# A change to a kernel

A Trainium2 kernel in Tile. Each change is traced through the code before it is run; then its result is given, and at the end why.

## The inputs

From the reference program:

~~~python
D_MODEL = 2048
BATCH = 1
SEQ = 1024
DEPTH = 1
D_MIX = D_MODEL
CONV_K = 4
S5_WIDTH = D_MIX // 4
S5_GROUP = 16
S5_NGROUPS = S5_WIDTH // S5_GROUP
S5_STATE = 64
S5_DT_MIN = 1e-3
S5_DT_MAX = 1e-1
ML_HEADS = 4
ML_DV = 192
ML_DQK = ML_DV // 2
ML_WIDTH = ML_HEADS * ML_DV
ML_QK_DIM = ML_HEADS * ML_DQK
ML_CHUNK = 64
SSD_WIDTH = D_MIX - S5_WIDTH - ML_WIDTH
SSD_HEADDIM = 64
SSD_HEADS = SSD_WIDTH // SSD_HEADDIM
SSD_GROUPS = 4
SSD_RATIO = SSD_HEADS // SSD_GROUPS
SSD_STATE = 128
SSD_CHUNK = 128
SSD_CONV_DIM = SSD_WIDTH + 2 * SSD_GROUPS * SSD_STATE
SSD_DT_MIN = 1e-3
SSD_DT_MAX = 1e-1
IN_SIZES = (S5_WIDTH, S5_WIDTH,
            2 * ML_QK_DIM, ML_WIDTH,
            ML_HEADS, ML_HEADS, ML_WIDTH,
            ML_WIDTH,
            SSD_CONV_DIM, SSD_HEADS, SSD_WIDTH)
N_IN = sum(IN_SIZES)
DEEPNORM_ALPHA = (2.0 * DEPTH) ** 0.25
DEEPNORM_BETA = (8.0 * DEPTH) ** -0.25
EPS = 1e-5
kernel_name = 'hybrid_s5_mlstm_ssd_parallel_heads'
~~~

The reference program's inputs, by name, type and shape:

~~~text
x: float32 [1, 1024, 2048]
w_in: float32 [1, 2048, 6676]
w_out: float32 [1, 2048, 2048]
ln_g: float32 [1, 2048]
ln_b: float32 [1, 2048]
s5_lambda_re: float32 [1, 32, 64]
s5_lambda_im: float32 [1, 32, 64]
s5_log_step: float32 [1, 32]
s5_b_re: float32 [1, 32, 64, 16]
s5_b_im: float32 [1, 32, 64, 16]
s5_c_re: float32 [1, 32, 16, 64]
s5_c_im: float32 [1, 32, 16, 64]
s5_d: float32 [1, 512]
s5_w_glu: float32 [1, 512, 512]
s5_b_glu: float32 [1, 512]
ml_conv_w: float32 [1, 4, 768]
ml_conv_b: float32 [1, 768]
ml_i_bias: float32 [1, 4]
ml_f_bias: float32 [1, 4]
ml_norm_g: float32 [1, 768]
ssd_conv_w: float32 [1, 4, 1792]
ssd_conv_b: float32 [1, 1792]
ssd_dt_bias: float32 [1, 12]
ssd_a_log: float32 [1, 12]
ssd_d: float32 [1, 12]
ssd_norm_g: float32 [1, 768]
~~~

## The kernel

This version passes the check below. Parts that the changes do not touch are left out, as marked.

~~~python
from contextlib import ExitStack, nullcontext
import concourse.bass as bass
import concourse.tile as tile
from concourse import mybir
from concourse.masks import make_identity
from concourse._compat import with_exitstack
F32 = mybir.dt.float32
F32R = mybir.dt.float32r
BF16 = mybir.dt.bfloat16
I32 = mybir.dt.int32
AF = mybir.ActivationFunctionType
ALU = mybir.AluOpType
PSUM = bass.MemoryType.PSUM
DRAM = bass.MemoryType.DRAM
P = 128
L = 1024
D = 2048
HT = 512
NK = 16
EPS = 1e-5
ALPHA = 2.0 ** 0.25
# ... lines 22 to 28 stand in the diff
    _COLS[_k] = (NCOL, _w)
    NCOL += _w
@with_exitstack
def hybrid_trunk(ctx: ExitStack, tc: tile.TileContext, a: dict, out: bass.AP, dbg=None):
    nc = tc.nc
    pe, act, dve, pool, sync = nc.tensor, nc.scalar, nc.vector, nc.gpsimd, nc.sync
    cp = ctx.enter_context(tc.tile_pool(name="cp", bufs=1))
# ... lines 36 to 43 stand in the diff
    if dbg is not None:
        mixT = dbg
    else:
        mixT = dr.tile([D, L], F32, name="mixT", tag="mixT")
    def gt(name, shape=(P, HT), dtype=F32):
        return gp.tile(list(shape), dtype, name=name, tag="g")
    def pm(name):
        return mx.tile([P, HT], F32, name=name, tag="mx")
    ident = cp.tile([P, P], F32, name="ident")
    make_identity(nc, ident)
    tri = cp.tile([P, P], F32, name="tri")
# ... lines 55 to 66 left out
    cols = cp.tile([P, NCOL], F32, name="cols")
    def col(nm, shape=None):
# ... lines 69 to 73 left out
    cw_s, cb_s = col("ssd_conv_w", 14), col("ssd_conv_b")
    cw_q, cb_q = col("ml_conv_w", 6), col("ml_conv_b")
    d_col, sg_col, mg_col = col("ssd_d"), col("ssd_norm_g"), col("ml_norm_g")
    bglu = col("s5_b_glu")
    def late_constants():
        sync.dma_start(out=cols, in_=a["cols"])
        sync.dma_start(out=gbias, in_=a["gate_bias"].partition_broadcast(P))
        sync.dma_start(out=nega, in_=a["ssd_a_log"].partition_broadcast(P))
        yield
        act.activation(out=nega, in_=nega, func=AF.Exp)
        dve.tensor_scalar_mul(nega, nega, -1.0)
        yield
    halo_s = cp.tile([P, 14, 3], F32, name="halo_s")
# ... lines 87 to 98 stand in the diff
        t = gt(nm, (np_, HT))
        sync.dma_start(out=t, in_=rowd[h][row].partition_broadcast(np_))
        return t
    s5d = {}
# ... lines 103 to 108 stand in the diff
        def __init__(self):
            self.q, self.acc = [], 0.0
        def add(self, gen, rate=1.0):
            self.q.append((gen, rate))
        def tick(self):
            if not self.q:
                return
            self.acc += self.q[0][1]
            while self.acc >= 1.0 and self.q:
# ... lines 118 to 123 stand in the diff
                    pass
            self.q, self.acc = [], 0.0
    bg = Background()
    warm = gt("warm", dtype=BF16)
    dve.memset(warm, 0.0)
    wps = mx.tile([P, HT], F32, name="warmp", tag="mx")
    for _ in range(NWARM):
        pe.matmul(wps, lhsT=warm[:, 0:P], rhs=warm, start=True, stop=True)
    def split(raw, th, tl):
        act.copy(out=th, in_=raw)
        dve.tensor_sub(out=tl, in0=raw, in1=th.bitcast(F32))
    class Tokens:
        def __init__(self, src, nm, early=False):
            self.src, self.nm, self.h, self.l, self.early = src, nm, [], [], early
        def load(self, kk):
            assert kk == len(self.h)
# ... lines 140 to 146 stand in the diff
            split(r, th, tl)
            self.h.append(th)
            self.l.append(tl)
        def load_early(self, kk):
            th = xp.tile([P, 2, HT], F32R, name=f"{self.nm}h{kk}", tag="xh")
            tl = xp.tile([P, 2, HT], F32R, name=f"{self.nm}l{kk}", tag="xl")
            if kk == 0:
                W.begin()
            for i in range(2):
                r = gt(f"{self.nm}r{kk}{i}")
                sync.dma_start(out=r, in_=self.src(kk)[:, i])
                split(r, th[:, i], tl[:, i])
                if kk == 0:
# ... lines 160 to 192 stand in the diff
            sync.dma_start(out=r[:, i], in_=src[:, i])
            split(r[:, i], th[:, i], tl[:, i])
        def next(self, ahead=True):
            if not self.ready:
                self.emit()
            t = self.ready.pop(0)
            if ahead and not self.ready and self.at < len(self.plan):
                self.emit()
            return t
    W = Weights()
    def plan_c(t):
        W.plan += [(a["w_c"][t, u], (P, 8, P)) for u in range(2)]
    def plan_t(src, N):
        W.plan += [(src[u], (P, 2, N)) for u in range(8)]
    def proj_c(X, nm):
        ps = pj.tile([P, HT], F32, name=nm + "p", tag="pj")
        for u in range(2):
            wh, wl = W.next()
            for k in range(8):
                K = u * 8 + k
                x_h, x_l = X.h[K // 2][:, K % 2, :], X.l[K // 2][:, K % 2, :]
                pe.matmul(ps, lhsT=wh[:, k, :], rhs=x_h, start=(K == 0), stop=False)
                pe.matmul(ps, lhsT=wh[:, k, :], rhs=x_l, start=False, stop=False)
                pe.matmul(ps, lhsT=wl[:, k, :], rhs=x_h, start=False, stop=(K == 15))
            if u == 0:
                bg.tick()
        return ps
    def proj_pair(X, N, nm, evac, toks, lead):
        ps = {t: pj.tile([P, HT], F32, name=f"{nm}p{t}", tag="pj") for t in toks}
        units = []
        for i in range(8 + lead):
            if i < 8:
                units.append(W.next())
            for t, u in ((toks[0], i), (toks[1], i - lead)):
                if not 0 <= u < 8:
                    continue
                wh, wl = units[u]
                for k in range(2):
                    s_h, s_l = X.h[u][:, k, t * P:(t + 1) * P], X.l[u][:, k, t * P:(t + 1) * P]
                    o = ps[t][:, :N]
                    K = 2 * u + k
# ... lines 234 to 240 left out
    def proj_t(X, N, nm, evac, toks=(0, 1, 2, 3), before=None, after=None):
        ps = {t: pj.tile([P, HT], F32, name=f"{nm}p{t}", tag="pj") for t in toks}
        for u in range(8):
            if before is not None:
                before(u)
            wh, wl = W.next()
            if u in (0, 7):
                order = [(t, k) for t in toks for k in range(2)]
            else:
                order = [(t, k) for k in range(2) for t in toks]
            for t, k in order:
                K = 2 * u + k
                s_h, s_l = X.h[u][:, k, t * P:(t + 1) * P], X.l[u][:, k, t * P:(t + 1) * P]
                o = ps[t][:, :N]
                pe.matmul(o, lhsT=s_h, rhs=wh[:, k, :], start=(K == 0), stop=False)
                pe.matmul(o, lhsT=s_h, rhs=wl[:, k, :], start=False, stop=False)
                pe.matmul(o, lhsT=s_l, rhs=wh[:, k, :], start=False, stop=(K == 15))
                if K == 15:
                    evac(t, ps[t])
            if after is not None:
                after(u)
            bg.tick()
    def conv(ps, halo, cw, cb, t, dest, nm):
        stg = sp.tile([P, 3 + HT], F32, name=nm + "st", tag="cst")
        act.copy(out=stg[:, 3:], in_=ps)
        pool.tensor_copy(out=stg[:, 0:3], in_=halo[:, t, :])
        pool.tensor_copy(out=halo[:, t, :], in_=stg[:, HT:HT + 3])
        c = gt(nm + "cv")
        dve.tensor_scalar(out=c, in0=stg[:, 0:HT], scalar1=cw[:, t, 0:1], scalar2=cb[:, t:t + 1], op0=ALU.mult, op1=ALU.add)
        for j in range(1, 4):
            dve.scalar_tensor_tensor(out=c, in0=stg[:, j:j + HT], scalar=cw[:, t, j:j + 1], in1=c, op0=ALU.mult, op1=ALU.add)
        act.activation(out=dest, in_=c, func=AF.Silu)
    def gates(h, G):
# ... lines 274 to 289 left out
        DT = sp.tile([P, 4, 12], F32, name=n + "DT", tag="DT")
        LC = gt(n + "LC", (P, 4, 68))
# ... lines 292 to 299 left out
        ps = pm(n + "cs")
        pe.matmul(ps[:, :144], lhsT=tri, rhs=LC[:, :, 0:36], start=True, stop=True)
        NC = sp.tile([P, 4, 36], F32, name=n + "NC", tag="NC")
# ... lines 303 to 307 left out
        act.copy(out=ac, in_=pr[0:12, :])
        sync.dma_start(out=rowd[h][0:12], in_=ac)
        b = gt(n + "b", (4, HT))
        act.copy(out=b, in_=pr[32:36, :])
        pt = pm(n + "t")
        for c in range(4):
            pe.transpose(pt[0:68, c * P:(c + 1) * P], LC[:, c, :], ident)
        lf = gt(n + "lf", (4, HT))
        act.copy(out=lf, in_=pt[32:36, :])
        ir = gt(n + "ir", (4, HT))
        act.copy(out=ir, in_=pt[64:68, :])
        return NC, b, lf, ir
    def ssd_super(h, sgp, tiles, DT, NC, ys):
        n = f"s{h}{sgp}"
        xs, BT, CT = tiles[0:3], tiles[3:5], tiles[5:7]
# ... lines 323 to 348 left out
        def fetch(k):
            pbs[k] = spread(h, 6 * sgp + k, n + f"A{k}")
# ... lines 351 to 372 left out
        def states(gg):
# ... lines 374 to 377 left out
            for c in range(4):
# ... lines 379 to 385 left out
                else:
                    for r in range(3):
                        sl = slice(64 * r, 64 * r + 64)
# ... lines 389 to 391 left out
        def ypair(t):
            y = pm(n + f"y{t}")
            ks = (2 * t, 2 * t + 1)
            for c in range(4):
                sl = slice(c * P, (c + 1) * P)
                for q, k in enumerate(ks):
                    pe.matmul(y[64 * q:64 * q + 64, sl], lhsT=dtx[:, c, k, :], rhs=Ms[k][:, sl], start=(c == 0), stop=False, skip_group_check=True)
            for c in range(4):
                sl = slice(c * P, (c + 1) * P)
# ... lines 401 to 440 left out
        yield
        yield
        ypair(1)
        yield
# ... lines 445 to 455 stand in the diff
        ps = pm(f"ms{h}")
        pe.matmul(ps, lhsT=ones, rhs=sm, start=True, stop=True)
        rs = gt(f"rs{h}")
        dve.tensor_scalar_add(rs, ps, EPS)
        act.activation(out=rs, in_=rs, func=AF.Sqrt)
        dve.reciprocal(rs, rs)
        yield
        for t in range(6):
            dve.scalar_tensor_tensor(out=yg[t], in0=yg[t], scalar=sg_col[:, t:t + 1], in1=rs, op0=ALU.mult, op1=ALU.mult)
            sync.dma_start(out=mixT[1280 + t * P:1280 + (t + 1) * P, h * HT:(h + 1) * HT], in_=yg[t])
            if t % 2:
                yield
    def ml_gates(h, G, NC, b, lf, ir, res):
# ... lines 469 to 482 left out
        Bj = sp.tile([P, 4, 4], F32, name=n + "Bj", tag="mBj")
        dve.tensor_tensor(out=Bj, in0=G[:, :, 16:20], in1=NC[:, :, 32:36], op=ALU.add)
        yield
        yield
        mt = pm(n + "mt")
        for c in range(4):
            pe.transpose(mt[:, 4 * c:4 * c + 4], m[:, c * P:(c + 1) * P], ident[0:4, 0:4])
        em = sp.tile([P, 16], F32, name=n + "em", tag="mem")
        act.activation(out=em, in_=mt[:, 0:16], func=AF.Exp, scale=-1.0)
        res += [Bj, em]
    def relay(dst, src, t):
        r = t * P
        while r < (t + 1) * P:
            hd = r // 96
# ... lines 497 to 504 stand in the diff
        Dm, qs, Pm, wk = [None] * 4, [None] * 4, [None] * 4, [None] * 4
        sprd = {}
        def fetch(hd):
            sprd[hd] = spread(h, 16 + hd, n + f"A2{hd}", 96), spread(h, 12 + hd, n + f"A{hd}")
        def scores(hd):
            E, Dm[hd] = sprd.pop(hd)
            act.activation(out=E, in_=E, func=AF.Exp)
            for c in range(4):
                sl = slice(c * P, (c + 1) * P)
                dve.scalar_tensor_tensor(out=Dm[hd][:, sl], in0=Dm[hd][:, sl], scalar=Bj[:, c, hd:hd + 1], in1=low, op0=ALU.add, op1=ALU.min)
# ... lines 515 to 518 left out
        def weigh(hd):
            pS = pm(n + f"S{hd}")
            for c in range(4):
                sl = slice(c * P, (c + 1) * P)
# ... lines 523 to 532 left out
        def chunk(c, hd):
            sl = slice(c * P, (c + 1) * P)
            v = vx[:, c, hd, :]
            po = pm(n + f"o{hd}{c}")
            first = h == 0 and c == 0
# ... lines 538 to 571 left out
        for c in range(4):
            for p in range(2):
                pool.tensor_copy(out=den[:, 4 * c + 2 * p:4 * c + 2 * p + 2], in_=hm[c][p][:, :, 192:193].rearrange("p a o -> p (a o)"))
        nd = sp.tile([P, 16], F32, name=n + "nd", tag="mnd")
        dve.scalar_tensor_tensor(out=nd, in0=den, scalar=-1.0, in1=den, op0=ALU.mult, op1=ALU.max)
        dve.tensor_tensor(out=nd, in0=nd, in1=em, op=ALU.max)
        dve.reciprocal(nd, nd)
        t1 = sp.tile([P, 16], F32, name=n + "t1", tag="mt1")
        dve.tensor_mul(out=t1, in0=nd, in1=nd)
        dve.tensor_mul(out=t1, in0=t1, in1=msq)
        dve.tensor_scalar(out=t1, in0=t1, scalar1=1.0 / 192.0, scalar2=EPS, op0=ALU.mult, op1=ALU.add)
        act.activation(out=t1, in_=t1, func=AF.Sqrt)
# ... lines 584 to 598 stand in the diff
            w = 1
            for x_ in shape[1:]:
                w *= x_
# ... lines 602 to 607 left out
            if len(shape) == 3:
                v = v.rearrange("p (x y) -> p x y", x=shape[1])
            return v.bitcast(dtype) if dtype != F32 else v
        mul, add, sub = ALU.mult, ALU.add, ALU.subtract
        MAGIC = 12582912.0
        def ts(o, i, s1, o1, s2=None, o2=None):
# ... lines 614 to 624 left out
        def exp_acc(x, p, wk):
            y, k, f, k1, e, i1 = wk
# ... lines 627 to 649 left out
        for t_, nm in ((b1, "s5_b1"), (b2, "s5_b2"), (c1, "s5_c1"), (c2, "s5_c2")):
# ... lines 651 to 661 left out
        x2, r2 = st((P, 2, 32)), st((P, 2, 32))
        tt(x2[:, 0, :], lre, step, mul)
        ts(x2[:, 1, :], x2[:, 0, :], 8.0, mul)
        exp_acc(x2, r2, [st((P, 2, 32)) for _ in range(5)] + [st((P, 2, 32), I32)])
        dve.tensor_copy(out=rho, in_=r2[:, 1, :])
        yield
        th = st()
        tt(th, lim, step, mul)
        n, y, z, sn, cs = (st() for _ in range(5))
# ... lines 671 to 685 left out
        fl, odd, sg, f2, no = (st() for _ in range(5))
# ... lines 687 to 757 left out
        for _ in range(3):
# ... lines 759 to 791 left out
        act.copy(out=f1[0:64], in_=bfr[0:64])
        act.copy(out=f1[64:128], in_=bfi[64:128])
        act.copy(out=f2_[0:64], in_=bfi[0:64])
        act.copy(out=f2_[64:128], in_=bfr[64:128])
        act.mul(a2[0:64], afi[0:64], -1.0)
        act.copy(out=a2[64:128], in_=afi[64:128])
# ... lines 798 to 817 left out
        for sb in range(8):
            g4 = slice(4 * sb, 4 * sb + 4)
            sh = [P, 4, 8, 16]
# ... lines 821 to 845 left out
    def s5_batch(sb, gT, ctx_):
        n = f"s5m{sb}"
        bt, hf = sb // 2, sb % 2
        def ld(nm):
            t_ = gt(n + nm)
            sync.dma_start(out=t_, in_=s5d[nm][sb])
            return t_
        def ld_half(nm, r0):
            t_ = gt(n + nm)
            for q in (0, 64):
# ... lines 856 to 867 stand in the diff
        for g in range(4):
            pe.transpose(ps[:, g * P:(g + 1) * P], up[:, g * P:(g + 1) * P], ident)
        U = gt(n + "U")
        act.copy(out=U, in_=ps)
# ... lines 872 to 876 left out
        A = pm(n + "b")
# ... lines 878 to 881 left out
        act.copy(out=As[64:128], in_=A[0:64])
# ... lines 883 to 891 left out
        act.copy(out=ws[64:128], in_=w[0:64])
        x1, x2, X = gt(n + "x1"), gt(n + "x2"), gt(n + "X", (P, 4, P))
# ... lines 894 to 900 left out
        K = s5d["K"]
# ... lines 902 to 905 left out
        ps = pm(n + "y")
        for g in range(4):
            sl = slice(g * P, (g + 1) * P)
# ... lines 909 to 927 left out
    def s5_mix(gT):
        for b in range(4):
            gT.append([gt(f"gT{b}{h}") for h in range(2)])
        ctxs = [{} for _ in range(4)]
        gens = [s5_batch(sb, gT, ctxs[sb // 2]) for sb in range(8)]
        live, t = [], 0
        while gens or live:
            if gens and t % 2 == 0:
                live.append(gens.pop(0))
            live = [g for g in live if next(g, live) is not live]
            t += 1
            yield
    def glu_split(h, gT, gs):
        gs += [[], []]
        for k in range(4):
            th, tl = gt(f"ggh{h}{k}", dtype=F32R), gt(f"ggl{h}{k}", dtype=F32R)
            split(gT[k][h], th, tl)
            gs[0].append(th)
            gs[1].append(tl)
            if k % 2:
                yield
    def glu(h, gT, gs):
        gh, gl = gs
        for u in range(2):
            wh, wl = W.next()
            for nn in range(2):
                nb = 2 * u + nn
                ps = pj.tile([P, HT], F32, name=f"glu{h}{nb}", tag="pj")
                for k in range(4):
                    sl = slice(nn * P, nn * P + P)
                    pe.matmul(ps, lhsT=wh[:, k, sl], rhs=gh[k], start=(k == 0), stop=False)
                    pe.matmul(ps, lhsT=wh[:, k, sl], rhs=gl[k], start=False, stop=False)
                    pe.matmul(ps, lhsT=wl[:, k, sl], rhs=gh[k], start=False, stop=(k == 3))
                sg = gt(f"gsg{h}{nb}")
                act.activation(out=sg, in_=ps, func=AF.Sigmoid, bias=bglu[:, nb:nb + 1])
                sz = gt(f"gsz{h}{nb}")
                sync.dma_start(out=sz, in_=s5d["z"][nb * P:(nb + 1) * P, h * HT:(h + 1) * HT])
                dve.tensor_mul(out=sg, in0=sg, in1=gT[nb][h])
# ... lines 966 to 1008 stand in the diff
            act.copy(out=vx[:, t, 0:2, 0:192], in_=ps[:, 20:404].rearrange("p (a b) -> p a b", b=192))
        def ev_b(t, ps):
            act.copy(out=vx[:, t, 2:4, 0:192], in_=ps[:, 0:384].rearrange("p (a b) -> p a b", b=192))
        proj_t(X, 404, f"vga{h}", ev_a)
        DT, LC = gates(h, G)
        cu = []
        def late(u):
            if u == 3:
# ... lines 1017 to 1046 stand in the diff
            ps = proj_c(X, f"qk{h}_{t}")
            dst = gt(f"qk{h}_{t}")
            conv(ps, halo_q, cw_q, cb_q, t, dst, f"qc{h}{t}")
# ... lines 1050 to 1085 stand in the diff
        dve.bn_aggr(out=mv, in_=st[t])
        rs = sp.tile([P, 1], F32, name=f"lrs{h}{t}", tag="lrs")
        dve.tensor_scalar_add(rs, mv[:, 1:2], EPS)
        act.activation(out=rs, in_=rs, func=AF.Sqrt)
        dve.reciprocal(rs, rs)
        return mv, rs
    def layer_norm(h, t, r, st, ready=None):
        mv, rs = ready or ln_stats(h, t, st)
        for nb in range(4):
            o = r[t][nb]
            dve.scalar_tensor_tensor(out=o, in0=o, scalar=mv[:, 0:1], in1=lng[nb], op0=ALU.subtract, op1=ALU.mult)
            dve.scalar_tensor_tensor(out=o, in0=o, scalar=rs, in1=lnb[nb], op0=ALU.mult, op1=ALU.add)
            sync.dma_start(out=out[h * HT + t * P:h * HT + (t + 1) * P, nb * HT:(nb + 1) * HT], in_=o)
            yield
    def outproj(h, X, Xn):
        r = [[None] * 4 for t in range(4)]
        st = [sp.tile([P, 4, 6], F32, name=f"bst{h}{t}", tag=f"bst{t}") for t in range(4)]
        for nb in range(4):
# ... lines 1104 to 1113 left out
            if h == 1 and nb == 3:
# ... lines 1115 to 1118 left out
                bg.add(layer_norm(h, 1, r, st))
                proj_pair(X, HT, f"op{h}{nb}b", ev, (2, 3), 4)
                bg.drain()
                with tc.high_priority():
                    sts = [ln_stats(h, t, st) for t in (2, 3)]
                for t in (2, 3):
                    for _ in layer_norm(h, t, r, st, sts[t - 2]):
                        pass
            else:
                def after(u):
                    if u == 2:
                        residual(range(4))
# ... lines 1131 to 1152 stand in the diff
def _lay_out(inp):
    import numpy as np
    g = {k: np.asarray(v) for k, v in inp.items()}
    r = {}
    x = g["x"][0]
    r["x"] = np.ascontiguousarray(x)
    r["xT"] = np.ascontiguousarray(x.T.reshape(8, 2, P, 2, HT).transpose(3, 0, 2, 1, 4))
    w = g["w_in"][0]
    o = _OFF
    cols = [o["xbc"] + P * t for t in range(14)] + [o["qk"] + P * t for t in range(6)] + [o["sz"] + P * t for t in range(6)] + [o["s5z"] + P * t for t in range(4)]
    r["w_c"] = np.ascontiguousarray(np.stack([w[:, c:c + P].reshape(2, 8, P, P).transpose(0, 2, 1, 3) for c in cols]))
# ... lines 1164 to 1171 stand in the diff
    r["ssd_a_log"] = g["ssd_a_log"][0]
    r["ssd_conv_w"] = np.ascontiguousarray(g["ssd_conv_w"][0].reshape(4, 14, P).transpose(2, 1, 0))
    r["ssd_conv_b"] = np.ascontiguousarray(g["ssd_conv_b"][0].reshape(14, P).T)
    r["ml_conv_w"] = np.ascontiguousarray(g["ml_conv_w"][0].reshape(4, 6, P).transpose(2, 1, 0))
    r["ml_conv_b"] = np.ascontiguousarray(g["ml_conv_b"][0].reshape(6, P).T)
    r["ssd_d_col"] = np.ascontiguousarray(np.repeat(g["ssd_d"][0], 64).reshape(6, P).T)
    r["ssd_norm_g"] = np.ascontiguousarray(g["ssd_norm_g"][0].reshape(6, P).T)
    r["ml_norm_g"] = np.ascontiguousarray(g["ml_norm_g"][0].reshape(6, P).T)
    def dup(v):
        return np.concatenate([v.T, v.T], 0)
    def stack(u, v):
        return np.ascontiguousarray(np.concatenate([u, v], 1).transpose(1, 0, 2))
# ... lines 1184 to 1186 left out
    r["s5_c1"], r["s5_c2"] = stack(cr, ci), stack(ci, cr)
    r["s5_d"] = g["s5_d"][0].reshape(32, 16)
    r["w_glu"] = np.ascontiguousarray(g["s5_w_glu"][0].reshape(4, P, 2, 256).transpose(2, 1, 0, 3))
    cat = {
# ... lines 1191 to 1193 left out
        "s5_b_glu": np.ascontiguousarray(g["s5_b_glu"][0].reshape(4, P).T),
        "s5_lre": dup(g["s5_lambda_re"][0]), "s5_lim": dup(g["s5_lambda_im"][0]),
        "s5_lst": np.repeat(g["s5_log_step"][0][None, :], P, 0),
    }
    r["cols"] = np.ascontiguousarray(np.concatenate([cat[k] for k in _COLS], 1))
# ... lines 1199 to 1205 stand in the diff
    import concourse.bacc as _bacc
    import concourse.tile as _tile
    from concourse import mybir as _mybir
    from concourse.bass_utils import run_bass_kernel_spmd as _run
# ... lines 1210 to 1212 left out
    for name in _ORDER:
        v = _np.ascontiguousarray(laid[name])
        arrays[f"in_{name}_dram"] = v
        args[name] = nc.dram_tensor(f"in_{name}_dram", v.shape, _mybir.dt.from_np(v.dtype), kind="ExternalInput").ap()
    o = nc.dram_tensor("out_0_dram", (L, D), F32, kind="ExternalOutput").ap()
# ... lines 1218 to 1221 left out
~~~

## The check

Each version is built for the chip and then run in the instruction-level simulator with its race detector on. The run must end, and the outputs must be finite and agree with the reference within bounds. A version can fail by a data race, a semaphore race, a deadlock, NaN or inf, wrong values, a read of memory that it has not written, or a refusal by the build. The simulator fills memory that was never written with NaN and refuses most reads of bytes that still belong to an earlier tile. Tile gives a tile its slot at its first write; tiles of one tag take their slots in the order in which the code first writes them, while other ready work may be reordered; a deadlock over slots is found when the kernel is built.

## Change 1, to the kernel above

~~~diff
--- before.py
+++ after.py
@@ -22,7 +22,7 @@
 QSC = 96.0 ** -0.5
 NEG = -1.0e30
 NWARM = 8
-NG = 28
+NG = 25
 _W = dict(ssd_conv_w=56, ssd_conv_b=14, ml_conv_w=24, ml_conv_b=6, ssd_d=6, ssd_norm_g=6, ml_norm_g=6, s5_b_glu=4, s5_lre=32, s5_lim=32, s5_lst=32)
 _COLS, NCOL = {}, 0
 for _k, _w in _W.items():
@@ -36,8 +36,6 @@
     xp = ctx.enter_context(tc.tile_pool(name="xp", bufs=8))
     wp = ctx.enter_context(tc.tile_pool(name="wp", bufs=3))
     gp = ctx.enter_context(tc.tile_pool(name="gp", bufs=NG))
-    sp = ctx.enter_context(tc.tile_pool(name="sp", bufs=2))
-    hp = ctx.enter_context(tc.tile_pool(name="hp", bufs=1))
     pj = ctx.enter_context(tc.tile_pool(name="pj", bufs=4, space=PSUM))
     mx = ctx.enter_context(tc.tile_pool(name="mx", bufs=4, space=PSUM))
     dr = ctx.enter_context(tc.tile_pool(name="dr", bufs=1, space=DRAM))
@@ -87,12 +85,8 @@
     halo_q = cp.tile([P, 6, 3], F32, name="halo_q")
     pool.memset(halo_s, 0.0)
     pool.memset(halo_q, 0.0)
-    st_s = cp.tile([P, 768], F32, name="st_s")
-    st_m = cp.tile([96, 4, 193], F32, name="st_m")
     mcar = cp.tile([4, 1], F32, name="mcar")
     pool.memset(mcar, 0.0)
-    vx = cp.tile([P, 4, 4, 193], F32, name="vx")
-    pool.memset(vx[:, :, :, 192:193], 1.0)
     rho = cp.tile([P, 32], F32, name="rho")
     rowd = [dr.tile([20, HT], F32, name=f"rowd{h}", tag=f"rowd{h}") for h in range(2)]
     def spread(h, row, nm, np_=P):
@@ -103,6 +97,9 @@
     for nm in ("R", "O", "T"):
         s5d[nm] = dr.tile([8, P, HT], F32, name="s5" + nm, tag="s5" + nm)
     s5d["K"] = dr.tile([240, HT], F32, name="s5K", tag="s5K")
+    og = dr.tile([L, 768], F32, name="og", tag="og")
+    zg = dr.tile([L, 768], F32, name="zg", tag="zg")
+    szd = dr.tile([768, L], F32, name="szd", tag="szd")
     s5d["u"] = dr.tile([L, HT], F32, name="s5u", tag="s5u")
     s5d["z"] = dr.tile([HT, L], F32, name="s5z", tag="s5z")
     class Background:
@@ -118,6 +115,11 @@
                 self.acc -= 1.0
                 if next(self.q[0][0], self) is self:
                     self.q.pop(0)
+        def finish(self, gen):
+            while any(g is gen for g, _ in self.q):
+                for _ in self.q[0][0]:
+                    pass
+                self.q.pop(0)
         def drain(self):
             for g, _ in self.q:
                 for _ in g:
@@ -140,7 +142,7 @@
             if self.early:
                 self.load_early(kk)
                 return
-            r = wp.tile([P, 2, HT], F32, name=f"{self.nm}r{kk}", tag="wr")
+            r = wp.tile([P, 2, HT], F32, name=f"{self.nm}r{kk}", tag="wr", bufs=4)
             sync.dma_start(out=r, in_=self.src(kk))
             th = xp.tile([P, 2, HT], F32R, name=f"{self.nm}h{kk}", tag="xh")
             tl = xp.tile([P, 2, HT], F32R, name=f"{self.nm}l{kk}", tag="xl")
@@ -160,33 +162,44 @@
                     W.piece(i)
             self.h.append(th)
             self.l.append(tl)
+    def fetch(item, n):
+        src, shape, *more = item
+        r = wp.tile(list(shape), F32, name=n + "r", tag="wr", bufs=4)
+        sync.dma_start(out=r, in_=src)
+        if more:
+            src2, op, keep = more
+            r2 = wp.tile(list(shape), F32, name=n + "q", tag="wr", bufs=4)
+            sync.dma_start(out=r2, in_=src2)
+            dve.tensor_tensor(out=r, in0=r, in1=r2, op=op)
+            if keep is not None:
+                sync.dma_start(out=keep, in_=r)
+        return r
     class Weights:
         def __init__(self):
             self.plan, self.ready, self.at, self.spare = [], [], 0, set()
         def emit(self):
             if self.at in self.spare:
-                src, shape = self.plan[self.at]
-                n = f"w{self.at}"
+                item, n = self.plan[self.at], f"w{self.at}"
                 self.at += 1
-                r = wp.tile(list(shape), F32, name=n + "r", tag="wr")
-                sync.dma_start(out=r, in_=src)
+                r = fetch(item, n)
                 th, tl = ([gt(f"{n}{x}{i}", dtype=F32R) for i in range(2)] for x in "hl")
                 for i in range(2):
                     split(r[:, i], th[i], tl[i])
                 self.ready.append((th, tl))
                 return
-            src, (r, th, tl) = self.alloc()
-            sync.dma_start(out=r, in_=src)
+            item, n = self.plan[self.at], f"w{self.at}"
+            r = fetch(item, n)
+            th, tl = self.parts()
             split(r, th, tl)
             self.ready.append((th, tl))
-        def alloc(self):
+        def parts(self):
+            shape, n = list(self.plan[self.at][1]), f"w{self.at}"
+            self.at += 1
+            return wp.tile(shape, F32R, name=n + "h", tag="wh"), wp.tile(shape, F32R, name=n + "l", tag="wl")
+        def begin(self):
             src, shape = self.plan[self.at]
-            n = f"w{self.at}"
-            self.at += 1
-            return src, (wp.tile(list(shape), F32, name=n + "r", tag="wr"), wp.tile(list(shape), F32R, name=n + "h", tag="wh"),
-                         wp.tile(list(shape), F32R, name=n + "l", tag="wl"))
-        def begin(self):
-            self.first = self.alloc()
+            r = wp.tile(list(shape), F32, name=f"w{self.at}r", tag="wr", bufs=4)
+            self.first = src, (r, *self.parts())
             self.ready.append(self.first[1][1:])
         def piece(self, i):
             src, (r, th, tl) = self.first
@@ -445,11 +458,13 @@
         ypair(2)
     def ssd_finish(h, yg):
         sm = gt(f"sm{h}")
-        act.activation(out=sm, in_=yg[0], func=AF.Square)
-        for t in range(1, 6):
-            sq = gt(f"sq{h}{t}")
-            act.activation(out=sq, in_=yg[t], func=AF.Square)
-            pool.tensor_add(out=sm, in0=sm, in1=sq)
+        for t in range(6):
+            z = gt(f"szs{h}{t}")
+            sync.dma_start(out=z, in_=szd[t * P:(t + 1) * P, h * HT:(h + 1) * HT])
+            dve.tensor_mul(out=yg[t], in0=yg[t], in1=z)
+            act.activation(out=z if t else sm, in_=yg[t], func=AF.Square)
+            if t:
+                dve.tensor_add(out=sm, in0=sm, in1=z)
             if t % 2:
                 yield
         yield
@@ -497,8 +512,9 @@
             e = min((hd + 1) * 96, (t + 1) * P)
             sync.dma_start(out=dst[hd][r - hd * 96:e - hd * 96, :], in_=src[r - t * P:e - t * P, :])
             r = e
-    def ml_mix(h, qT, kT, Bj, em, res):
+    def ml_mix(h, qT, kT, mlg, res):
         n = f"m{h}"
+        Bj, em = mlg
         hm = [[None, None] for _ in range(4)]
         msq = sp.tile([P, 16], F32, name=n + "msq", tag="msq")
         dec = sp.tile([96, 4, 4], F32, name=n + "dec", tag="mdec")
@@ -584,15 +600,32 @@
         dve.reciprocal(t1, t1)
         dve.tensor_mul(out=nd, in0=nd, in1=t1)
         res += [hm, nd]
-    def ml_finish(h, hm):
-        for t in range(6):
-            pt = pm(f"mf{h}{t}")
-            for c in range(4):
-                pe.transpose(pt[:, c * P:(c + 1) * P], hm[c][t // 3].rearrange("p a b -> p (a b)")[:, (t % 3) * P:(t % 3 + 1) * P], ident)
-            o = gt(f"mo{h}{t}")
-            dve.tensor_scalar_mul(o, pt, mg_col[:, t:t + 1])
-            sync.dma_start(out=mixT[HT + t * P:HT + (t + 1) * P, h * HT:(h + 1) * HT], in_=o)
-            yield
+    def ml_finish(h, mm):
+        hm, s = mm
+        hg = [[None, None] for _ in range(4)]
+        for p in range(2):
+            for t in range(4):
+                sg, sz = gt(f"sgo{h}{p}{t}", (P, 2, 192)), gt(f"mzs{h}{p}{t}", (P, 2, 192))
+                rows, cs = slice(h * HT + t * P, h * HT + (t + 1) * P), slice(384 * p, 384 * p + 384)
+                sync.dma_start(out=sg.rearrange("p a b -> p (a b)"), in_=og[rows, cs])
+                sync.dma_start(out=sz.rearrange("p a b -> p (a b)"), in_=zg[rows, cs])
+                for q in range(2):
+                    dve.scalar_tensor_tensor(out=sg[:, q, :], in0=hm[t][p][:, q, 0:192], scalar=s[:, 4 * t + 2 * p + q:4 * t + 2 * p + q + 1],
+                                             in1=sg[:, q, :], op0=ALU.mult, op1=ALU.mult)
+                dve.tensor_mul(out=sg, in0=sg, in1=sz)
+                hg[t][p] = sg.rearrange("p a b -> p (a b)")
+                if t % 2:
+                    yield
+            for t in range(3 * p, 3 * p + 3):
+                yield from mf_tile(h, hg, t)
+    def mf_tile(h, hg, t):
+        pt = pm(f"mf{h}{t}")
+        for c in range(4):
+            pe.transpose(pt[:, c * P:(c + 1) * P], hg[c][t // 3][:, (t % 3) * P:(t % 3 + 1) * P], ident)
+        o = gt(f"mo{h}{t}")
+        dve.tensor_scalar_mul(o, pt, mg_col[:, t:t + 1])
+        sync.dma_start(out=mixT[HT + t * P:HT + (t + 1) * P, h * HT:(h + 1) * HT], in_=o)
+        yield
     def s5_setup():
         cur = [None, HT, 0]
         def st(shape=(P, 32), dtype=F32):
@@ -856,12 +889,13 @@
                 sync.dma_start(out=t_[q:q + 64], in_=s5d["T"][sb, r0:r0 + 64])
             return t_
         if hf == 0:
-            ctx_["ub"] = sp.tile([P, 8, P], F32, name=n + "u", tag="s5u", bufs=1)
-            sync.dma_start(out=ctx_["ub"], in_=s5d["u"].rearrange("(j s) c -> j s c", s=8)[:, :, bt * P:(bt + 1) * P])
-        ub = ctx_["ub"]
+            ctx_["ub"] = [gt(n + f"u{i}", (P, 4, P)) for i in range(2)]
+            for i in range(2):
+                sync.dma_start(out=ctx_["ub"][i], in_=s5d["u"].rearrange("(j s) c -> j s c", s=8)[:, 4 * i:4 * i + 4, bt * P:(bt + 1) * P])
         up = gt(n + "up")
-        pool.tensor_copy(out=up.rearrange("p (g s c) -> p g s c", g=4, s=8),
-                         in_=ub[:, :, 64 * hf:64 * hf + 64].rearrange("p s (g c) -> p g s c", g=4))
+        for i in range(2):
+            pool.tensor_copy(out=up.rearrange("p (g s c) -> p g s c", g=4, s=8)[:, :, 4 * i:4 * i + 4, :],
+                             in_=ctx_["ub"][i][:, :, 64 * hf:64 * hf + 64].rearrange("p s (g c) -> p g s c", g=4))
         R = ld("R")
         yield
         ps = pm(n + "U")
@@ -966,43 +1000,167 @@
                 pool.tensor_mul(out=sg, in0=sg, in1=sz)
                 sync.dma_start(out=mixT[nb * P:(nb + 1) * P, h * HT:(h + 1) * HT], in_=sg)
             bg.tick()
+    GT, GC = 2, [(26, 27), (28, 29), (20, 21), (22, 23), (24, 25)]
+    ORDER = (1, 2, 5, 6, 3, 7, 4)
+    sub, add = ALU.subtract, ALU.add
+    def quarters(src, shape, n):
+        k1, k2 = (dr.tile(list(shape), F32, name=n + x, tag=n + x) for x in "pq")
+        return {1: (src(0, 0), shape), 2: (src(1, 0), shape), 5: (src(0, 1), shape, src(0, 0), sub, k1), 6: (src(1, 1), shape, k1, sub, k2),
+                3: (src(1, 1), shape), 7: (src(1, 1), shape, src(0, 1), sub, None), 4: (k2, shape, src(1, 0), sub, None)}
+    wt = [[quarters(lambda k, c, g=g, u=u: a["w_gt"][g, c, 4 * k + u], (P, 2, HT), f"tg{g}{u}") for u in range(4)] for g in range(GT)]
+    wc = [quarters(lambda k, c, p=p: a["w_c"][p[c], k], (P, 8, P), f"cg{p[0]}") for p in GC]
+    def left(u):
+        x = lambda h, k: a["xT"][h, 4 * k + u]
+        s1, s2 = (dr.tile([P, 2, HT], F32, name=f"xs{u}{i}", tag=f"xs{u}{i}") for i in range(2))
+        sh = (P, 2, HT)
+        return {1: (x(0, 0), sh), 2: (x(0, 1), sh), 5: (x(1, 0), sh, x(1, 1), add, s1), 6: (s1, sh, x(0, 0), sub, s2),
+                3: (x(0, 1), sh, s2, sub, None), 7: (x(0, 0), sh, x(1, 0), sub, None), 4: (x(1, 1), sh)}
+    xs = [left(u) for u in range(4)]
+    def stages(i):
+        t, c = [("t", g) for g in range(GT)], [("c", g) for g in range(len(GC))]
+        return c + t if i == 4 else t + c
+    for i in ORDER:
+        for kind, g in stages(i):
+            W.plan += [wt[g][u][i] for u in range(4)] if kind == "t" else [wc[g][i]]
+    class Operand:
+        def __init__(self, i):
+            self.i, self.h, self.l = i, [], []
+        def load(self, u):
+            n = f"p{self.i}{u}"
+            r = fetch(xs[u][self.i], n)
+            th = xp.tile([P, 2, HT], F32R, name=n + "h", tag="xh")
+            tl = xp.tile([P, 2, HT], F32R, name=n + "l", tag="xl")
+            split(r, th, tl)
+            self.h.append(th)
+            self.l.append(tl)
+    def put_t(g, half, blk, t, c):
+        rows = slice(half * HT + t * P, half * HT + (t + 1) * P)
+        if g == 0 and blk == 1:
+            sync.dma_start(out=s5d["u"][rows, :], in_=c)
+        elif g == 0:
+            act.activation(out=c, in_=c, func=AF.Sigmoid)
+            sync.dma_start(out=og[rows, 0:HT], in_=c)
+        elif blk == 0:
+            act.activation(out=c, in_=c, func=AF.Silu)
+            sync.dma_start(out=zg[rows, 0:HT], in_=c)
+        else:
+            act.activation(out=c[:, 0:256], in_=c[:, 0:256], func=AF.Silu)
+            act.activation(out=c[:, 256:512], in_=c[:, 256:512], func=AF.Sigmoid)
+            sync.dma_start(out=zg[rows, HT:768], in_=c[:, 0:256])
+            sync.dma_start(out=og[rows, HT:768], in_=c[:, 256:512])
+    def put_c(g, half, blk, c):
+        t = GC[g][blk]
+        act.activation(out=c, in_=c, func=AF.Silu)
+        cols_ = slice(half * HT, (half + 1) * HT)
+        if t >= 26:
+            sync.dma_start(out=s5d["z"][(t - 26) * P:(t - 25) * P, cols_], in_=c)
+        else:
+            sync.dma_start(out=szd[(t - 20) * P:(t - 19) * P, cols_], in_=c)
+    def block(nxt):
+        nstate = 0
+        state = {}
+        setup = s5_setup()
+        bg.add(late_constants(), 0.5)
+        bg.add(setup, 0.42)
+        gT = []
+        def new(n):
+            nonlocal nstate
+            nstate += 1
+            return zp.tile([P, HT], F32, name=n, tag="state") if nstate <= 24 else gt(n)
+        def evac(i, key, ps, put):
+            n = f"e{i}{key[0]}{key[1]}{key[2]}"
+            if i == 1:
+                state[key] = [new(n), None]
+                act.copy(out=state[key][0], in_=ps)
+                return
+            sa, sn = state[key]
+            if i == 2:
+                c = gt(n)
+                dve.tensor_add(out=c, in0=sa, in1=ps)
+                put(0, 0, c)
+            elif i == 5:
+                state[key][1] = new(n)
+                act.copy(out=state[key][1], in_=ps)
+            elif i == 6:
+                dve.tensor_add(out=sa, in0=sa, in1=ps)
+                dve.tensor_add(out=sn, in0=sn, in1=sa)
+            elif i == 3:
+                c = gt(n)
+                dve.tensor_add(out=c, in0=sn, in1=ps)
+                put(0, 1, c)
+            elif i == 7:
+                dve.tensor_add(out=sn, in0=sn, in1=ps)
+                dve.tensor_add(out=sa, in0=sa, in1=ps)
+                put(1, 1, sn)
+            else:
+                dve.tensor_sub(out=sa, in0=sa, in1=ps)
+                put(1, 0, sa)
+        def prod_t(i, X, g, before=None, after=None):
+            ps = [pj.tile([P, HT], F32, name=f"b{i}{g}{t}", tag="pj") for t in range(4)]
+            for u in range(4):
+                if before is not None:
+                    before(u)
+                wh, wl = W.next()
+                order = [(t, k) for t in range(4) for k in range(2)] if u in (0, 3) else [(t, k) for k in range(2) for t in range(4)]
+                for t, k in order:
+                    K = 2 * u + k
+                    s_h, s_l = X.h[u][:, k, t * P:(t + 1) * P], X.l[u][:, k, t * P:(t + 1) * P]
+                    pe.matmul(ps[t], lhsT=s_h, rhs=wh[:, k, :], start=(K == 0), stop=False)
+                    pe.matmul(ps[t], lhsT=s_h, rhs=wl[:, k, :], start=False, stop=False)
+                    pe.matmul(ps[t], lhsT=s_l, rhs=wh[:, k, :], start=False, stop=(K == 7))
+                    if K == 7:
+                        evac(i, ("t", g, t), ps[t], lambda half, blk, c: put_t(g, half, blk, t, c))
+                if after is not None:
+                    after(u)
+                bg.tick()
+        def prod_c(i, X, g):
+            ps = pj.tile([P, HT], F32, name=f"b{i}c{g}", tag="pj")
+            wh, wl = W.next()
+            for K in range(8):
+                x_h, x_l = X.h[K // 2][:, K % 2, :], X.l[K // 2][:, K % 2, :]
+                pe.matmul(ps, lhsT=wh[:, K, :], rhs=x_h, start=(K == 0), stop=False)
+                pe.matmul(ps, lhsT=wh[:, K, :], rhs=x_l, start=False, stop=False)
+                pe.matmul(ps, lhsT=wl[:, K, :], rhs=x_h, start=False, stop=(K == 7))
+            evac(i, ("c", g, 0), ps, lambda half, blk, c: put_c(g, half, blk, c))
+            bg.tick()
+        X = Tokens(lambda u: xs[u][1][0], "p1", True)
+        for j, i in enumerate(ORDER):
+            if i == 4:
+                bg.finish(setup)
+                bg.add(s5_mix(gT), 0.8)
+            Xn = Operand(ORDER[j + 1]) if i != 4 else None
+            order = stages(i)
+            for m, (kind, g) in enumerate(order):
+                if kind == "c":
+                    prod_c(i, X, g)
+                    if Xn is not None and g < 4:
+                        Xn.load(g)
+                else:
+                    if i == 4 and m == len(order) - 1:
+                        for u in range(4):
+                            nxt.load(u)
+                    prod_t(i, X, g, X.load if i == 1 and g == 0 else None, (lambda u: nxt.load(4 + u)) if i == 4 and m == len(order) - 1 else None)
+            X = Xn
+        return gT
     def sg_tiles(sgp):
         return [3 * sgp + i for i in range(3)] + [6 + 2 * sgp, 7 + 2 * sgp] + [10 + 2 * sgp, 11 + 2 * sgp]
     for h in range(2):
-        plan_t(a["w_s5u"], HT)
-        for t in range(4):
-            plan_c(26 + t)
         plan_t(a["w_vga"], 404)
-        plan_t(a["w_t384"][0], 384)
+        plan_t(a["w_vgb"], 384)
+        for t in range(14, 20):
+            plan_c(t)
+        if h == 0:
+            for _ in range(2):
+                W.plan += [(a["w_glu"][u], (P, 4, 256)) for u in range(2)]
         for t in sg_tiles(0):
             plan_c(t)
-        if h == 1:
-            for _ in range(2):
-                W.plan += [(a["w_glu"][u], (P, 4, 256)) for u in range(2)]
-        for t in sg_tiles(1):
+        for t in sg_tiles(1)[:3]:
             plan_c(t)
-        for t in range(14, 26):
-            plan_c(t)
-        for i in range(1, 5):
-            plan_t(a["w_t384"][i], 384)
+        plan_t(a["w_x4"], HT)
     for nb in (0, 1, 2, 3, 0, 1, 2, 3, 3):
         plan_t(a["w_out"][nb], HT)
     W.spare = {len(W.plan) - 8 + i for i in (3, 4, 5)}
-    def half(h, X, Xn, pre, first):
-        def ev_u(t, ps):
-            u = gt(f"uo{h}{t}")
-            act.copy(out=u, in_=ps)
-            sync.dma_start(out=s5d["u"][h * HT + t * P:h * HT + (t + 1) * P, :], in_=u)
-        proj_t(X, HT, f"su{h}", ev_u, before=first)
-        gT, gs = [], [[], []]
-        if h == 1:
-            bg.add(s5_mix(gT))
-        for t in range(4):
-            ps = proj_c(X, f"s5z{h}_{t}")
-            z = gt(f"s5zs{h}{t}")
-            act.activation(out=z, in_=ps, func=AF.Silu)
-            sync.dma_start(out=s5d["z"][t * P:(t + 1) * P, h * HT:(h + 1) * HT], in_=z)
-            bg.tick()
+    def half(h, X, Xn, gT):
         G = sp.tile([P, 4, 20], F32, name=f"G{h}", tag="G")
         def ev_a(t, ps):
             dve.tensor_tensor(out=G[:, t, :], in0=ps[:, 0:20], in1=gbias, op=ALU.add)
@@ -1017,30 +1175,14 @@
                 cu.extend(cumulate(h, LC))
         proj_t(X, 384, f"vgb{h}", ev_b, after=late)
         NC, b, lf, ir = cu
-        yg, mlg = [], []
-        def xbc(sgp):
-            tiles = []
-            for t in sg_tiles(sgp):
-                ps = proj_c(X, f"xbc{h}_{t}")
-                dst = gt(f"xc{h}_{t}")
-                conv(ps, halo_s, cw_s, cb_s, t, dst, f"xb{h}{t}")
-                tiles.append(dst)
-                bg.tick()
-            return tiles
-        if h == 1:
+        yg, mlg, mm = [], [], []
+        if h == 0:
+            bg.drain()
+        mg = ml_gates(h, G, NC, b, lf, ir, mlg)
+        bg.add(mg)
+        gs = [[], []]
+        if h == 0:
             bg.add(glu_split(0, gT, gs[0]))
-        tiles = xbc(0)
-        bg.drain()
-        if h == 1:
-            bg.add(glu_split(1, gT, gs[1]))
-            glu(0, gT, gs[0])
-            bg.drain()
-            glu(1, gT, gs[1])
-        bg.add(ml_gates(h, G, NC, b, lf, ir, mlg))
-        bg.add(ssd_super(h, 0, tiles, DT, NC, yg), 1.5)
-        tiles = xbc(1)
-        bg.drain()
-        bg.add(ssd_super(h, 1, tiles, DT, NC, yg), 1.5)
         qT = [gt(f"qT{h}{i}", (96, HT)) for i in range(4)]
         kT = [gt(f"kT{h}{i}", (96, HT)) for i in range(4)]
         for t in range(6):
@@ -1050,36 +1192,45 @@
             relay(qT if t < 3 else kT, dst, t % 3)
             bg.tick()
         bg.drain()
-        mm = []
-        bg.add(ml_mix(h, qT, kT, mlg[0], mlg[1], mm), 1.4)
-        for t in range(6):
-            ps = proj_c(X, f"sz{h}_{t}")
-            z = gt(f"szs{h}{t}")
-            act.activation(out=z, in_=ps, func=AF.Silu)
-            dve.tensor_mul(out=yg[t], in0=yg[t], in1=z)
+        if h == 0:
+            bg.add(glu_split(1, gT, gs[1]))
+            glu(0, gT, gs[0])
+            bg.drain()
+            glu(1, gT, gs[1])
+        def finish_conv(ps, t):
+            dst = gt(f"xc{h}_{t}")
+            conv(ps, halo_s, cw_s, cb_s, t, dst, f"xb{h}{t}")
+            return dst
+        def xbc(ts):
+            tiles = []
+            for t in ts:
+                tiles.append(finish_conv(proj_c(X, f"xbc{h}_{t}"), t))
+                bg.tick()
+            return tiles
+        mix = ml_mix(h, qT, kT, mlg, mm)
+        bg.add(mix, 1.4)
+        tiles = xbc(sg_tiles(0))
+        bg.finish(mix)
+        bg.add(ml_finish(h, mm), 2.4)
+        bg.add(ssd_super(h, 0, tiles, DT, NC, yg), 2.4)
+        tiles = xbc(sg_tiles(1)[:3])
+        ts = sg_tiles(1)[3:]
+        ps = [pj.tile([P, HT], F32, name=f"xbc{h}_{t}p", tag="pj") for t in ts]
+        for u in range(8):
+            wh, wl = W.next()
+            order = [(q, k) for q in range(4) for k in range(2)] if u in (0, 7) else [(q, k) for k in range(2) for q in range(4)]
+            for q, k in order:
+                K, sl = 2 * u + k, slice(q * P, (q + 1) * P)
+                x_h, x_l = X.h[u][:, k, :], X.l[u][:, k, :]
+                pe.matmul(ps[q], lhsT=wh[:, k, sl], rhs=x_h, start=(K == 0), stop=False)
+                pe.matmul(ps[q], lhsT=wh[:, k, sl], rhs=x_l, start=False, stop=False)
+                pe.matmul(ps[q], lhsT=wl[:, k, sl], rhs=x_h, start=False, stop=(K == 15))
+                if K == 15:
+                    tiles.append(finish_conv(ps[q], ts[q]))
+            Xn.load(u)
             bg.tick()
-        bg.drain()
-        hm, s = mm
-        bg.add(ssd_finish(h, yg))
-        hg = [[None, None] for _ in range(4)]
-        for p in range(2):
-            def ev_o(t, ps):
-                sg = gt(f"sgo{h}{p}{t}", (P, 384))
-                act.activation(out=sg, in_=ps[:, 0:384], func=AF.Sigmoid)
-                hg[t][p] = gt(f"hg{h}{p}{t}", (P, 2, 192))
-                for q in range(2):
-                    dve.scalar_tensor_tensor(out=hg[t][p][:, q, :], in0=hm[t][p][:, q, 0:192], scalar=s[:, 4 * t + 2 * p + q:4 * t + 2 * p + q + 1],
-                                             in1=sg[:, q * 192:(q + 1) * 192], op0=ALU.mult, op1=ALU.mult)
-            proj_t(X, 384, f"o{h}{p}", ev_o)
-        for p in range(2):
-            def ev_z(t, ps):
-                sz = gt(f"mzs{h}{p}{t}", (P, 384))
-                act.activation(out=sz, in_=ps[:, 0:384], func=AF.Silu)
-                o = hg[t][p].rearrange("p a b -> p (a b)")
-                dve.tensor_mul(out=o, in0=o, in1=sz)
-            proj_t(X, 384, f"z{h}{p}", ev_z, after=Xn.load if p == 1 else None)
-        bg.drain()
-        bg.add(ml_finish(h, hg))
+        bg.add(ssd_super(h, 1, tiles, DT, NC, yg), 1.8)
+        bg.add(ssd_finish(h, yg), 1.8)
     lng, lnb = [], []
     def ln_stats(h, t, st):
         mv = sp.tile([P, 2], F32, name=f"mv{h}{t}", tag="mv")
@@ -1131,22 +1282,30 @@
                     if h == 0 and nb == 3:
                         Xn.load(u)
                 proj_t(X, HT, f"op{h}{nb}", ev, after=after)
-            if h == 0 and nb == 0:
+            if h == 0 and nb == 2:
                 bg.drain()
                 for j in range(4):
                     for lst, nm in ((lng, "ln_g"), (lnb, "ln_b")):
-                        t_ = gt(f"{nm}{j}")
+                        t_ = rp.tile([P, HT], F32, name=f"{nm}{j}", tag="ln") if len(lng) + len(lnb) < 7 else gt(f"{nm}{j}")
                         sync.dma_start(out=t_, in_=a[nm][j * HT:(j + 1) * HT].partition_broadcast(P))
                         lst.append(t_)
         if h == 0:
             for t in range(4):
                 bg.add(layer_norm(h, t, r, st))
     mixsrc = lambda h: lambda kk: mixT[kk * 256:(kk + 1) * 256, h * HT:(h + 1) * HT].rearrange("(two p) n -> p two n", p=P)
-    X = [Tokens(lambda kk, h=h: a["xT"][h, kk], f"x{h}", h == 0) for h in range(2)] + [Tokens(mixsrc(h), f"y{h}") for h in range(2)]
-    bg.add(late_constants())
-    bg.add(s5_setup(), 0.85)
-    half(0, X[0], X[1], None, X[0].load)
-    half(1, X[1], X[2], None, None)
+    X = [Tokens(lambda kk, h=h: a["xT"][h, kk], f"x{h}") for h in range(2)] + [Tokens(mixsrc(h), f"y{h}") for h in range(2)]
+    with tc.tile_pool(name="zp", bufs=24) as zp:
+        gT = block(X[0])
+    sp = ctx.enter_context(tc.tile_pool(name="sp", bufs=2))
+    hp = ctx.enter_context(tc.tile_pool(name="hp", bufs=1))
+    st_s = hp.tile([P, 768], F32, name="st_s")
+    with tc.tile_pool(name="vp", bufs=1) as vp:
+        st_m = vp.tile([96, 4, 193], F32, name="st_m")
+        vx = vp.tile([P, 4, 4, 193], F32, name="vx")
+        pool.memset(vx[:, :, :, 192:193], 1.0)
+        half(0, X[0], X[1], gT)
+        half(1, X[1], X[2], None)
+    rp = ctx.enter_context(tc.tile_pool(name="rp", bufs=7))
     outproj(0, X[2], X[3])
     outproj(1, X[3], None)
 _OFF = dict(s5u=0, s5z=512, qk=1024, v=1792, i=2560, f=2564, o=2568, mz=3336, xbc=4104, dt=5896, sz=5908)
@@ -1164,8 +1323,10 @@
     def tm(m):
         return np.ascontiguousarray(m.reshape(8, 2, P, m.shape[1]).transpose(0, 2, 1, 3))
     r["w_vga"] = tm(np.concatenate([w[:, o["dt"]:o["dt"] + 12], w[:, o["f"]:o["f"] + 4], w[:, o["i"]:o["i"] + 4], w[:, o["v"]:o["v"] + 384]], 1))
-    r["w_t384"] = np.stack([tm(w[:, c:c + 384]) for c in (o["v"] + 384, o["o"], o["o"] + 384, o["mz"], o["mz"] + 384)])
-    r["w_s5u"] = tm(w[:, 0:512])
+    r["w_vgb"] = tm(w[:, o["v"] + 384:o["v"] + 768])
+    z2 = np.concatenate([w[:, o["mz"] + 512:o["mz"] + 768], w[:, o["o"] + 512:o["o"] + 768]], 1)
+    r["w_gt"] = np.stack([np.stack([tm(w[:, o["o"]:o["o"] + 512]), tm(w[:, 0:512])]), np.stack([tm(w[:, o["mz"]:o["mz"] + 512]), tm(z2)])])
+    r["w_x4"] = tm(np.concatenate([w[:, o["xbc"] + P * t:o["xbc"] + P * t + P] for t in (8, 9, 12, 13)], 1))
     wo = g["w_out"][0]
     r["w_out"] = np.stack([tm(wo[:, c * HT:(c + 1) * HT]) for c in range(4)])
     r["gate_bias"] = np.concatenate([g["ssd_dt_bias"][0], g["ml_f_bias"][0], g["ml_i_bias"][0]])
@@ -1199,7 +1360,7 @@
     r["ln_g"] = g["ln_g"][0]
     r["ln_b"] = g["ln_b"][0]
     return {k: r[k] for k in _ORDER}
-_ORDER = ["x", "xT", "w_c", "w_vga", "w_t384", "w_s5u", "w_out", "w_glu", "gate_bias", "ssd_a_log", "cols",
+_ORDER = ["x", "xT", "w_c", "w_vga", "w_vgb", "w_gt", "w_x4", "w_out", "w_glu", "gate_bias", "ssd_a_log", "cols",
           "s5_b1", "s5_b2", "s5_c1", "s5_c2", "s5_d", "ln_g", "ln_b"]
 def kernel(**inputs):
     import numpy as _np
~~~

### Trace

1. Hunks in order.
 - `NG` 28→25 (tag "g", 2 KiB each); `sp`, `hp` move to the end.
 - `st_s`, `st_m`, `vx` move to `hp` and `vp`; DRAM tiles `og`, `zg`, `szd` are added.
 - `Background.finish` is new; tag "wr" gets 4 buffers; `fetch`, `parts` and `begin` are rewritten.
 - `ssd_finish` multiplies by z read from `szd`; `ml_mix` takes `mlg`; `ml_finish` and `mf_tile` do the gating.
 - `s5_batch` holds `ub` as two "g" tiles.
 - The seven-product block scheme is new, with pool `zp` (24 x 2 KiB).
 - The weight plan and `half` are reordered, with a four-wide x4 stage; `ln` tiles go to `rp`; host arrays `w_vgb`, `w_gt`, `w_x4` are new.

2. Is the block algebra right? With A = x(h,k) and B = src(k,c), the entries are: 1: A11·B11. 2: A12·B21. 5: S1=A21+A22 with T1=B12−B11. 6: S2=S1−A11 with T2=B22−T1. 3: (A12−S2)·B22. 7: (A11−A21)(B22−B12). 4: A22·(T2−B21). In `evac`, `sa`=P1 and C11=P1+P2. Then `sn`=P5, `sa`=P1+P6, `sn`=P1+P6+P5, and C12=`sn`+P3. Product 7 gives `sn`=C22 and `sa`=P1+P6+P7. Product 4 gives C21=`sa`−P4. These are the identities of the Winograd form. The order (1,2,5,6,3,7,4) reads `sn` at 3 before 7 changes it, as needed.

3. Saved operands: `k1` is written at 5 and read at 6. `k2` is written at 6 and read at 4. `s1` is written at 5, `s2` at 6 and read at 3. Each has its own DRAM tag, the write is earlier in code, and both are tile accesses, so the dependency is recorded. A queue alone would not order them; the Trainium skill's DMA page says a dependent DMA needs the first one's semaphore, which Tile's wait supplies.

4. Destinations: `w_gt` is [[o 0:512, s5u],[mz 0:512, mz tail | o tail]]. `put_t` sends g=0, blk=1 to `s5d["u"]`, g=0, blk=0 through Sigmoid to `og[..0:HT]`, g=1, blk=0 through Silu to `zg`, and splits the last at 256. Columns agree. `put_c` gives tiles 26..29 to `s5z` and 20..25 to `szd`; `GC` covers each once. `s5d["u"]` is column block 1, complete after products 3 and 7. `s5_mix` is added at `i == 4`, so every row is written first.

5. Weight order: `W.plan` iterates `stages(i)` with 4 items for "t" and 1 for "c"; `block` consumes by the same function. The first item is a 2-tuple, so `src, shape = self.plan[self.at]` unpacks. In `half`, the use order is vga, vgb, 14..19, glu twice (h=0), sg0, 3,4,5, x4. The plan lists the same. `w_x4` holds 8,9,12,13, equal to `sg_tiles(1)[3:]`.

6. Does xh/xl (8 slots) deadlock? Each operand holds 4 and the next loads 4 during c stages g=0..3, after the operand before last is finished. At `i == 4`, `nxt.load(0..3)` takes the other four; `nxt.load(4+u)` comes in `after(u)`, once unit u of the last group has been read. In x4, `Xn.load(u)` follows the reads of `X.h[u]`. Slots suffice. `fetch` takes at most two of four "wr" slots, and both end once the subtraction or addition, the split and any store to `keep` are done.

7. Space, block phase: gp 51200, xp 65536, wp 4·4096+6·4096=40960, zp 49152: 206848 B. The limit is about 208 KiB, leaving about 6,000 for `cp`. Visible `cp` tiles: ident 512, tri 512, cols 218·4=872, halos 168+72, rho 128, small ones. Two more 512 B masks give about 3.4 KB; lines 55 to 66 are left out, so the total cannot be closed in bytes, but nothing printed exceeds it. In the later phase gp+wp+xp is 157696 against 159744 before, and `s5u` (4096) is gone. `rp` (14336) replaces `vp` (3088+12352=15440). It fits where the old kernel did.

8. Is `sp` used before it exists? `block` ticks `late_constants`, `s5_setup` and `s5_mix`. The printed `s5_batch` use is replaced by `gt`; other bodies show `st` and `gt`. Lines left out cannot be tested.

9. "g" slots at glu, h=0. Live: gT 8, gs[0] 8, qT 4, kT 4: 24. During qk t=5, just before kT[3] first exists: 23, `c` 24, `dst` 25; `c` ends with the Silu, so kT[3] reuses it. In `glu(0)`, sg is the 25th and `sz` would be the 26th. Does it block for ever? `dve.tensor_mul(out=sg, in0=sg, in1=gT[nb][h])` needs no slot and not `sz`, and is the last reader of gT[0][0]. It may run first as ready work, which frees that slot.

10. Next, the tick after u=0 starts `glu_split(1)`: live 6+8+8=22, and four more would be 26. The nb=2 and nb=3 matmuls, later in code, read the last of gs[0] and need only pj slots and weights in wp. They can run while the fourth tile waits, then gs[0] is freed. No cycle closes here.

11. Other "g" peaks: of 26 states, 24 sit in `zp`, and the two in "g" (`sn` of c3, c4) end at product 7. `ml_finish` makes 4 gated tiles per p, each with its z, beside the `hm` tiles that it reads, and `mf_tile` for t in 3p..3p+2 reads only `hg[c][p]`. Outproj's 16 residuals plus one ln tile are 17, below the old 24 of 28. `ml_mix` beside growing xc tiles, and `ssd_super` beside residuals, depend on omitted bodies; those counts stay open.

12. Do generators get inputs that exist? `ml_mix` unpacks `mlg` at its first step; `bg.drain()` before it finished `ml_gates`. `bg.finish(mix)` precedes `ml_finish`. For h=0, `bg.drain()` before glu_split ends `s5_mix`. X[2] rows 1280.. for half 0 need `ssd_finish(0)`, drained in half 1 before x4. X[3] is loaded at nb=3, after the drain at nb==2. `vx` and `st_m` have their last use in `mix`, finished before `vp` closes; `st_s` is in `hp`, which stays.

13. PSUM: prod_t uses 4 pj banks, each its own group with start at K=0 and stop at K=7; x4 uses 4 with K=0..15. Each of these groups owns its bank, so no `first_mm` of theirs clears another's bits. DVE instructions read one PSUM input. Pool touches only SBUF.

14. `s5_batch`: ub[i] holds s=4i..4i+3, and both copies fill all 8 s values of `up` before its transposes. `ssd_finish` writes `sm` at t=0 before adding.

15. Weighing: no printed line fails. The riskiest access is `sz` in `glu(0)` with 25 slots taken; the multiply by `gT[nb][h]` closes it. Residual risk is a slot deadlock in omitted bodies or a small overrun of space. The forecast is a pass.

Verdict before the run: it passes the check (chance of passing: 74 in 100).

### Result

The version passed the check. It also gave the right result on a Trainium2 chip.

## Why change 1 passed

A near version deadlocked:

~~~text
DeadlockException: Deadlock detected!
Tile e5c30_1964 (needed by I-1965, InstTensorCopy from kernel.py::1083) is waiting for a slot of tag 'state' of pool 'zp' (bufs=24); all of that tag's slots are held by e1c00_512, e1c10_565, e1c20_604, e1c30_666, e1c40_705, e1t00_321, e1t01_329, e1t02_337, e1t03_345, e1t10_455, e1t11_463, e1t12_471, e1t13_479, e5c00_1803, e5c10_1859, e5c20_1906, e5t00_1476, e5t01_1484, e5t02_1492, e5t03_1500, e5t10_1742, e5t11_1750, e5t12_1758, e5t13_1766.
Tile b602_2015 (needed by I-2039, InstMatmult from kernel.py::1108) is waiting for a slot of tag 'pj' of pool 'pj' (bufs=4); all of that tag's slots are held by b5c3_1929, b5c4_1976, b600_2013, b601_2014.
[cut]
~~~

From that version to this one:

~~~diff
--- before.py
+++ after.py
@@ -1067,5 +1067,5 @@
             nonlocal nstate
             nstate += 1
-            return zp.tile([P, HT], F32, name=n, tag="state") if nstate <= 48 else gt(n)
+            return zp.tile([P, HT], F32, name=n, tag="state") if nstate <= 24 else gt(n)
         def evac(i, key, ps, put):
             n = f"e{i}{key[0]}{key[1]}{key[2]}"
~~~

The place most likely to break is the product state. `evac` keeps two tiles per key: 8 "t" keys plus 5 "c" keys make 13, so 26 tiles, against `bufs=24`. All 13 first states live until product 4 and all 13 second ones until product 7, so no slot returns in time. The passing line `if nstate <= 24 else gt(n)` sends the last two, the product 5 states of c groups 3 and 4, to tag "g".

The near version wrote `nstate <= 48`, so all 26 asked `zp`. Its message lists the 24 holders: 13 `e1` tiles and 11 `e5` tiles. `e5c30_1964` is the 25th. Its copy would empty `b5c3_1929`, so that bank stays held; `b5c4_1976`, `b600_2013` and `b601_2014` hold the others, and `b602_2015` gets none. Products 6, 7 and 4, whose end would free the states, need those banks. That last link is read from the code, since the message is cut.

The deciding rule, that a tile waits for a slot of its tag, comes from the message. The count comes from the code. Two tiles in "g" leave 23 of 25 slots for the remaining work in that phase, and the build found no cycle.

The trace in hindsight. The forecast was right. Step 11 decided it: "of 26 states, 24 sit in `zp`, and the two in "g"" is exactly the split that the near version lacks, though the trace passes it in one sentence. Step 15 named another place, `sz` in `glu(0)`, as riskiest; no run shown tests that place alone. Recounted: 206848 bytes in step 7, 157696 against 159744, 24 "g" tiles in step 9, 22 in step 10. Steps 7, 8 and 11 rested partly on left-out lines. The pass settles their doubts for the build: the space fits, no generator body needs `sp` too early, and "g" with 25 slots does not deadlock. The run on the chip also gave the right result.

To carry over. When a kernel keeps partial results across several products, count the tiles alive at once against that tag's `bufs`, and check that the surplus goes to a tag with free slots. The products that would release them may themselves need PSUM banks held by the blocked copy.
